# A change to a kernel

A Trainium2 kernel in Tile. Each change is traced through the code before it is run; then its result is given, and at the end why.

## The inputs

From the reference program:

~~~python
D_MODEL = 1024
BATCH = 1
SEQ = 512
DEPTH = 2
POOL_WIDTH = D_MODEL // 4
POOL_WINDOWS = (2, 4, 8, 16)
POOL_GROUPS = len(POOL_WINDOWS)
POOL_GROUP_DIM = POOL_WIDTH // POOL_GROUPS
CONV_WIDTH = D_MODEL // 4
CONV_K = 3
HEAD_DIM = 64
ATTN_HEADS = 8
ATTN_WIDTH = ATTN_HEADS * HEAD_DIM
ROPE_DIM = HEAD_DIM // 4
ROPE_THETA = 500000.0
MOBA_BLOCK = 256
MOBA_TOPK = 3
Q_CHUNK = 32
N_BRANCH = 3
IN_WIDTH = POOL_WIDTH + 3 * CONV_WIDTH + 3 * ATTN_WIDTH + N_BRANCH * D_MODEL
D_FF = -(-8 * D_MODEL // (3 * 256)) * 256
EPS = 1e-6
NEG = -1e30
POS_OFFSET_MAX = 1024
kernel_name = "hybrid_pool_conv_moba_adaln_block"
_drawn_inputs = setup_inputs
def setup_inputs(seed: int = 0) -> dict:
    key = jax.random.key(seed)
    ks = jax.random.split(key, 24)
    L = DEPTH
    def nrm(k, shape, fan_in, gain=1.0):
        return gain * fan_in ** -0.5 * jax.random.normal(k, shape, jnp.float32)
    def gain_init(k, shape):
        return 1.0 + 0.1 * jax.random.normal(k, shape, jnp.float32)
    x = jax.random.normal(ks[0], (BATCH, SEQ, D_MODEL), jnp.float32)
    c = jax.random.normal(ks[1], (BATCH, D_MODEL), jnp.float32)
    positions = (jnp.arange(SEQ, dtype=jnp.int32)[None, :]
                 + jax.random.randint(ks[2], (BATCH, 1), 0, POS_OFFSET_MAX, dtype=jnp.int32))
    return {
        "x": x,
        "c": c,
        "positions": positions,
        "norm1_w": gain_init(ks[3], (L, D_MODEL)),
        "norm2_w": gain_init(ks[4], (L, D_MODEL)),
        "w_ada": nrm(ks[5], (L, D_MODEL, 6 * D_MODEL), D_MODEL, 0.5),
        "b_ada": 0.02 * jax.random.normal(ks[6], (L, 6 * D_MODEL), jnp.float32),
        "w_in": nrm(ks[7], (L, D_MODEL, IN_WIDTH), D_MODEL),
        "pool_w": nrm(ks[8], (L, POOL_GROUPS, POOL_GROUP_DIM, POOL_GROUP_DIM), POOL_GROUP_DIM),
        "pool_scale": gain_init(ks[9], (L, POOL_WIDTH)),
        "conv_w": nrm(ks[10], (L, CONV_K, CONV_WIDTH), CONV_K),
        "q_norm_w": gain_init(ks[11], (L, HEAD_DIM)),
        "k_norm_w": gain_init(ks[12], (L, HEAD_DIM)),
        "p_pool": nrm(ks[13], (L, POOL_WIDTH, D_MODEL), POOL_WIDTH),
        "p_conv": nrm(ks[14], (L, CONV_WIDTH, D_MODEL), CONV_WIDTH),
        "p_attn": nrm(ks[15], (L, ATTN_WIDTH, D_MODEL), ATTN_WIDTH),
        "w_out": nrm(ks[16], (L, D_MODEL, D_MODEL), D_MODEL),
        "w_gate": nrm(ks[17], (L, D_MODEL, D_FF), D_MODEL),
        "w_up": nrm(ks[18], (L, D_MODEL, D_FF), D_MODEL),
        "w_down": nrm(ks[19], (L, D_FF, D_MODEL), D_FF),
    }
def setup_inputs(seed=0):
    import zlib
    import numpy as np
    out = dict(_drawn_inputs(seed))
    spreads = {}
    factors = {'q_norm_w': 8.0, 'k_norm_w': 8.0}
    for name, (base, spread) in spreads.items():
        noise = np.random.default_rng([zlib.crc32(name.encode()), seed]).standard_normal(out[name].shape)
        drawn = base * np.exp(spread * noise) if base else spread * noise
        out[name] = __import__('jax').numpy.asarray(drawn.astype(out[name].dtype))
    for name, factor in factors.items():
        out[name] = (out[name] * factor).astype(out[name].dtype)
    return out
~~~

## The kernel

This version passes the check below. Parts that the changes do not touch are left out, as marked.

~~~python
import math
from collections import deque
from contextlib import ExitStack, nullcontext
import numpy as np
import concourse.bass as bass
import concourse.tile as tile
from concourse import mybir
from concourse._compat import with_exitstack
from concourse.masks import make_identity
F32 = mybir.dt.float32
F32R = mybir.dt.float32r
BF16 = mybir.dt.bfloat16
I32 = mybir.dt.int32
AF = mybir.ActivationFunctionType
ALU = mybir.AluOpType
AX = mybir.AxisListType
PSUM = bass.MemoryType.PSUM
P = 128
D = 1024
S = 512
L = 2
KT = D // P
HEADS = 8
HD = 64
PAIRS = HEADS // 2
TT = S // P
ROPE = HD // 4
HALF = ROPE // 2
THETA = 500000.0
WINDOWS = (2, 4, 8, 16)
NWIN = max(WINDOWS)
BLOCK = 256
DFF = 2816
NF = DFF // P
EPS = 1e-6
NEG = -1e30
SCALE = 1.0 / math.sqrt(HD)
C_BLOCKS = 8
FH = NF // 2
FA = 3
PARTS = ((3, 1, 1), (0, 0, 3), (0, 0, 2), (0, 0, 3))
SUMS_AHEAD = 4
DOTS = (8, 8, 2, 0)
RAW, BIG = 3, 46
C_N1, C_N2, C_ADA, C_PS, C_CW = 0, 8, 16, 64, 66
C_QK = 72
NCOL = 74
SH1, SC1, G1, SH2, SC2, G2 = range(6)
TWO_PI = 2.0 * math.pi
# ... lines 50 to 52 left out
ROUND = 1.5 * 2.0**23
PI_SAFE = 3.1415925
WARM = 9
# ... lines 56 to 59 left out
def hybrid_trunk(ctx, tc, xT, ws, ada, cols, pool_w, qk_w, crow, pos, con, out):
    nc = tc.nc
    V, A, T = nc.vector, nc.scalar, nc.tensor
    const = ctx.enter_context(tc.tile_pool(name="const", bufs=1))
    big = ctx.enter_context(tc.tile_pool(name="big", bufs=BIG))
    wp = ctx.enter_context(tc.tile_pool(name="wp", bufs=4))
    work = ctx.enter_context(tc.tile_pool(name="work", bufs=2))
    small = ctx.enter_context(tc.tile_pool(name="small", bufs=4))
    psum = ctx.enter_context(tc.tile_pool(name="psum", bufs=4, space=PSUM))
    uid = [0]
    def nm(s):
        uid[0] += 1
        return f"{s}{uid[0]}"
    def bigt(dt=F32R):
        return big.tile([P, S], dt, tag="big", name=nm("big"))
    def tmp():
        return work.tile([P, S], F32, tag="tmp", name=nm("tmp"), bufs=5)
    def ps_mm():
        return psum.tile([P, S], F32, tag="mm", name=nm("mm"), bufs=4)
    def ps_pair():
        return psum.tile([P, 2, S], F32, tag="pair", name=nm("pair"), bufs=2)
    def w4(shape, dt=F32):
        return work.tile(shape, dt, tag="w4", name=nm("w4"), bufs=6)
    def sm(shape, dt=F32, tag="sm", bufs=8):
        return small.tile(shape, dt, tag=tag, name=nm(tag), bufs=bufs)
    f32 = lambda ap: ap.bitcast(F32)
    TICK = 4 * S
# ... lines 87 to 90 left out
    def run_bulk(amount):
        credit[0] = min(credit[0] + amount, 4.0)
        while bulk and credit[0] >= 0:
            cost, fn = bulk.popleft()
            credit[0] -= cost
            fn()
    def flush_bulk():
        while bulk:
            bulk.popleft()[1]()
    def tick():
        for f in list(fibers):
            f[0] -= 1
            if f[0] <= 0:
                n = next(f[1], None)
                if n is None:
                    fibers.remove(f)
                else:
                    f[0] = n
        run_bulk(bulk_rate[0])
    def drain():
        while fibers:
            tick()
    def matmul(*a, **k):
        tc.keep_in_program_order(T.matmul(*a, **k))
    def pin(ins):
        return tc.keep_in_program_order(ins)
    def transpose(*a):
        tc.keep_in_program_order(T.transpose(*a))
    def mm3(o, lhs, rhs, start, stop, main=True, **more):
        matmul(o, lhs[0], rhs[0], start=start, stop=False, **more)
        matmul(o, lhs[0], rhs[1], start=False, stop=False, **more)
        matmul(o, lhs[1], rhs[0], start=False, stop=stop, **more)
        if main:
            clock[0] += o.shape[-1]
            if clock[0] >= TICK:
                clock[0] -= TICK
                tick()
    def cut(pair, *ix):
        return pair[0][ix], pair[1][ix]
    def table(func, after):
        A.activation(sm([P, 1], tag="tab", bufs=1), after, func)
    blank = const.tile([P, 1], F32, name="blank")
    V.memset(blank, 0.0)
    table(AF.Silu, blank)
    x = [const.tile([P, S], F32, name=f"x{k}") for k in range(KT)]
    colt = const.tile([P, L, NCOL], F32, name="colt")
    cont = const.tile([P, con.shape[1]], F32, name="cont")
    qkw = const.tile([P, L, 2, ROPE], F32, name="qkw")
    post = const.tile([P, TT], I32, name="post")
    csil = const.tile([P, D], F32, name="csil")
# ... lines 141 to 146 left out
    INVC = [cont[:, 4:4 + NWIN], cont[:, 4 + NWIN:4 + 2 * NWIN]]
    FREQ = cont[:, 4 + 2 * NWIN:4 + 2 * NWIN + HALF]
    ident = const.tile([P, P], F32, name="ident")
    make_identity(nc, ident)
    ones_r = const.tile([P, P], F32R, name="ones")
    ones = f32(ones_r)
    nc.gpsimd.memset(ones, 1.0)
    mask = const.tile([P, P], F32, name="mask")
    nc.gpsimd.memset(mask, 0.0)
    nc.gpsimd.affine_select(out=mask, in_=mask, compare_op=ALU.is_ge, fill=NEG,
                            base=0, pattern=[[-1, P]], channel_multiplier=1)
    epst = const.tile([P, 1], F32, name="epst")
# ... lines 159 to 161 left out
    for blocks in _plan():
        for i, b in enumerate(blocks):
            place[b] = (off, len(blocks), i)
        off += len(blocks) * P * P
    def runs(l, blocks):
        i = 0
        while i < len(blocks):
            off, n, at = place[blocks[i]]
            j = i + 1
            while j < len(blocks) and place[blocks[j]] == (off, n, at + j - i):
                j += 1
            src = ws[l, off:off + n * P * P].rearrange("(p f) -> p f", p=P)
            yield i, j - i, src[:, at * P:(at + j - i) * P]
            i = j
    def fetch(tile, l, blocks):
        for i, n, src in runs(l, blocks):
            nc.sync.dma_start(tile[:, i:i + n].rearrange("p b n -> p (b n)"), src)
    HK = KT // 2
    class Sums:
        def __init__(self, l, m, j):
            self.l, self.m, self.j = l, m, j
        def blocks(self, kk, jj):
            return [(self.m, kk * HK + c, self.j + jj) for c in range(HK)]
        def source(self, kk, jj):
            (_, n, src), = runs(self.l, self.blocks(kk, jj))
            return src
        def begin(self):
            self.s12, self.s43 = w4([P, 2, HK * P]), w4([P, 2, HK * P])
            targets = ((self.s12[:, 0], (1, 1)), (self.s43[:, 1], (0, 0)))
            for dst, _ in targets:
                nc.gpsimd.dma_start(dst, self.source(0, 1))
            for dst, other in targets:
                nc.gpsimd.dma_start(dst, self.source(*other), accum_op=ALU.add)
        def first(self):
            raw = rawt()
            fetch(raw, self.l, self.blocks(0, 0) + self.blocks(1, 0))
            flat = raw.rearrange("p (g b) n -> p g (b n)", g=2)
            pin(V.tensor_add(self.s12[:, 1], self.s12[:, 0], flat[:, 0]))
            pin(V.tensor_add(self.s43[:, 0], self.s12[:, 1], flat[:, 1]))
            return split_w(raw, C_BLOCKS)
        def sums(self, which):
            t = (self.s12, self.s43)[which]
            return split_w(t.rearrange("p g (b n) -> p (g b) n", n=P), C_BLOCKS)
    class GateUp:
        SUBS = 7
        def __init__(self, l, j):
            self.l, self.pair = l, [Sums(l, m, j) for m in ("gate", "up")]
        def begin(self):
            for s in self.pair:
                s.begin()
        def load(self, sub):
            if sub < 2:
                return self.pair[sub].first()
            if sub < 6:
                return self.pair[sub % 2].sums(sub // 2 - 1)
            raw = rawt()
            fetch(raw, self.l, self.pair[0].blocks(1, 1) + self.pair[1].blocks(1, 1))
            return split_w(raw, C_BLOCKS)
    def feed_forward():
        column = lambda m, n: [(m, k, n) for k in range(KT)]
        j0 = 0
        for along, single, pairs in PARTS:
            if along:
                yield from ([(m, k, j0 + j) for m in ("gate", "up") for j in range(along)] for k in range(KT))
            j = j0 + along
            for _ in range(single):
                yield from (column("gate", j), column("up", j))
                j += 1
            for _ in range(pairs):
                yield j
                j += 2
            down = [("down", k, n) for n in range(KT) for k in range(j0, j)]
            yield from (down[i:i + C_BLOCKS] for i in range(0, len(down), C_BLOCKS))
            j0 = j
    items = []
    for l in range(L):
        first_part = [b for b in _plan() if b[0][0] not in ("gate", "up", "down")]
        for blocks in first_part + list(feed_forward()):
            if isinstance(blocks, int):
# ... lines 241 to 244 left out
    at = [0, 0]
    loaded = deque()
    hold, dots_after, last_split, scaled = [None], [None], [None], [None]
    def rawt():
        return wp.tile([P, C_BLOCKS, P], F32, tag="raw", name=nm("raw"), bufs=RAW)
    def split_w(raw, n):
        hi = wp.tile([P, C_BLOCKS, P], F32R, tag="whi", name=nm("whi"), bufs=5)
        A.activation(hi[:, :n], raw[:, :n], AF.Copy)
        lo = wp.tile([P, C_BLOCKS, P], F32R, tag="wlo", name=nm("wlo"), bufs=5)
        with tc.issue_after(hold[0].ins) if hold[0] is not None else nullcontext():
            ins = V.tensor_sub(lo[:, :n], raw[:, :n], f32(hi)[:, :n])
        pin(ins)
        return hi, lo
    split_after, last_hi = [None], [None]
    fetch_after = [None]
    def load_w():
        while at[1] < min(at[0] + 1 + SUMS_AHEAD, len(items)):
            sums, sub = items[at[1]]
            if sums is not None and sub == 0:
                sums.begin()
            at[1] += 1
        sums, what = items[at[0]]
        at[0] += 1
        if sums is not None:
            return sums.load(what)
        l, blocks = what
        raw = rawt()
        with tc.issue_after(fetch_after[0].ins) if fetch_after[0] is not None else nullcontext():
            fetch(raw, l, blocks)
        with tc.issue_after(split_after[0].ins) if split_after[0] is not None else nullcontext():
            return split_w(raw, len(blocks))
    ahead_now = [4]
    def next_w(ahead=None):
        ahead = ahead_now[0] if ahead is None else ahead
        while at[0] < len(items) and len(loaded) <= ahead:
            loaded.append(load_w())
        return loaded.popleft()
    def wblk(w, b):
        return w[0][:, b, :], w[1][:, b, :]
    def wrow(w, b0):
        return (w[0][:, b0:b0 + 4, :].rearrange("p b n -> p (b n)"),
                w[1][:, b0:b0 + 4, :].rearrange("p b n -> p (b n)"))
    mod = [const.tile([P, 6, KT], F32, name=f"mod{l}") for l in range(L)]
    amod = [[const.tile([P, KT], F32, name=f"am{l}{i}") for i in range(2)] for l in range(L)]
    def fold_scale(l, i, j0, j1):
        part = SC1 if i == 0 else SC2
        nw = colt[:, l, (C_N1 if i == 0 else C_N2) + j0:(C_N1 if i == 0 else C_N2) + j1]
        V.scalar_tensor_tensor(amod[l][i][:, j0:j1], mod[l][:, part, j0:j1], 1.0, nw,
                               op0=ALU.add, op1=ALU.mult)
    def ada_dot(aw, l, part, j):
        return V.scalar_tensor_tensor(aw, aw, 1.0, csil, op0=ALU.mult, op1=ALU.mult,
                                      accum_out=mod[l][:, part, j:j + 1])
    def issued_after(ins):
        return tc.issue_after(ins.ins) if ins is not None else nullcontext()
    def ada_first_load(j, after=None, parts=(SC1, SH1)):
        tiles = {}
        for part in parts:
            tiles[part] = w4([P, D])
            with issued_after(after):
                nc.sync.dma_start(tiles[part], ada[0, part, j])
        return tiles
    first_dots = {}
    abias = const.tile([P, KT], F32, name="abias")
    minus = const.tile([P, KT], F32, name="minus")
    def ada_first(j, tiles, part):
        first_dots[j, part] = pin(ada_dot(tiles[part], 0, part, j))
        m = mod[0][:, part, j:j + 1]
        if part == SC1:
            ins = A.activation(amod[0][0][:, j:j + 1], m, AF.Identity, scale=minus[:, j:j + 1],
                               bias=abias[:, j:j + 1])
        else:
            ins = A.activation(m, m, AF.Identity, bias=colt[:, 0, C_ADA + part * KT + j:C_ADA + part * KT + j + 1])
        if j == 0:
            pin(ins)
    def ada_step(l, part, j, early):
        aw = wp.tile([P, D], F32, tag="raw", name=nm("raw"), bufs=RAW) if early else w4([P, D])
        nc.sync.dma_start(aw, ada[l, part, j])
        with tc.issue_after(dots_after[0].ins) if dots_after[0] is not None else nullcontext():
            ins = ada_dot(aw, l, part, j)
        pin(ins)
    def ada_end(l, part):
        m = mod[l][:, part]
        V.tensor_add(m, m, colt[:, l, C_ADA + part * KT:C_ADA + (part + 1) * KT])
        if part in (SC1, SC2):
            fold_scale(l, 0 if part == SC1 else 1, 0, KT)
        if part == G1:
            V.tensor_scalar(m, m, 0.5, None, op0=ALU.mult)
    def ada_tasks(l, parts, early=False):
        out = []
        for part in parts:
            for j in range(KT):
                out.append((1.2, lambda part=part, j=j: ada_step(l, part, j, early)))
            out.append((0.2, lambda part=part: ada_end(l, part)))
        return out
    cosc = const.tile([P, TT, ROPE], F32, name="cosc")
    sins = const.tile([P, TT, ROPE], F32, name="sins")
    def rotary():
        posf = const.tile([P, TT], F32, name="posf")
        pin(V.tensor_copy(posf, post))
        ang = const.tile([P, TT, HALF], F32, name="ang")
        pin(V.tensor_mul(ang, posf.unsqueeze(2).to_broadcast([P, TT, HALF]),
                     FREQ.unsqueeze(1).to_broadcast([P, TT, HALF])))
        for which in range(2):
            y = sm([P, TT, HALF], tag="rope", bufs=4)
            pin(V.tensor_scalar(y, ang, 1.0 / TWO_PI, 0.25 * which, op0=ALU.mult, op1=ALU.add))
            pin(V.tensor_scalar(y, y, ROUND, ROUND, op0=ALU.add, op1=ALU.subtract))
            r = sm([P, TT, HALF], tag="rope", bufs=4)
            pin(V.scalar_tensor_tensor(r, y, -RED1, ang, op0=ALU.mult, op1=ALU.add))
            pin(V.scalar_tensor_tensor(r, y, -RED2, r, op0=ALU.mult, op1=ALU.add))
            pin(V.scalar_tensor_tensor(r, y, -RED3, r, op0=ALU.mult, op1=ALU.add))
            pin(V.tensor_scalar(r, r, 0.5 * math.pi * which, PI_SAFE, op0=ALU.add, op1=ALU.min))
            pin(V.tensor_scalar(r, r, -PI_SAFE, None, op0=ALU.max))
            dst = (sins, cosc)[which]
            pin(A.activation(dst[:, :, :HALF], r, AF.Sin))
            pin(V.tensor_copy(dst[:, :, HALF:], dst[:, :, :HALF]))
    class Norm:
        def __init__(self, one=False):
            self.one = one
            self.low = []
            self.acc = bigt(F32)
            self.last = bigt(F32)
            self.sums = [(bigt(), bigt()) for _ in range(1 if one else 2)]
            self.rstd = bigt(F32)
            self.hi = [bigt() for _ in range(KT)]
            self.lo = [bigt() for _ in range(KT)]
        def add(self, k, lo, hi):
            if k == 0:
                A.activation(self.acc[:, lo:hi], x[k][:, lo:hi], AF.Square)
            elif k < KT - 1:
                sq = tmp()
                A.activation(sq[:, lo:hi], x[k][:, lo:hi], AF.Square)
                V.tensor_add(self.acc[:, lo:hi], self.acc[:, lo:hi], sq[:, lo:hi])
                if k == KT - 2 and not self.one:
                    self.split(0, self.acc[:, lo:hi], lo, hi)
            elif self.one:
                c = slice(lo, hi)
                pin(V.tensor_mul(self.last[:, c], x[k][:, c], x[k][:, c]))
                pin(V.tensor_add(self.acc[:, c], self.acc[:, c], self.last[:, c]))
                self.split(0, self.acc[:, c], lo, hi)
            else:
                c = slice(lo, hi)
                A.activation(self.sums[1][0][:, c], x[k][:, c], AF.Square)
                pin(V.tensor_mul(self.last[:, c], x[k][:, c], x[k][:, c]))
                pin(V.tensor_sub(self.sums[1][1][:, c], self.last[:, c], f32(self.sums[1][0])[:, c]))
        def split(self, i, src, lo, hi):
            c = slice(lo, hi)
            A.activation(self.sums[i][0][:, c], src, AF.Copy)
            V.tensor_sub(self.sums[i][1][:, c], src, f32(self.sums[i][0])[:, c])
        def stat(self, lo, hi, bank):
            parts = [t for s in self.sums for t in s]
            for n, t in enumerate(parts):
                matmul(bank[:, lo:hi], ones_r, t[:, lo:hi], start=(n == 0), stop=(n == len(parts) - 1))
            self.newton(lo, hi, bank)
        def newton(self, lo, hi, bank):
            n = hi - lo
            ss = bank[:, lo:hi]
            y, t = tmp(), tmp()
            A.activation(y[:, :n], ss, AF.Abs_reciprocal_sqrt, bias=epst, scale=1.0 / D)
            V.scalar_tensor_tensor(t[:, :n], ss, D * EPS, y[:, :n], op0=ALU.add, op1=ALU.mult)
            V.scalar_tensor_tensor(t[:, :n], t[:, :n], -0.5 / D, y[:, :n], op0=ALU.mult, op1=ALU.mult)
            V.scalar_tensor_tensor(self.rstd[:, lo:hi], t[:, :n], 1.5, y[:, :n],
                                   op0=ALU.add, op1=ALU.mult)
            self.y = y
        def apply(self, l, i, k, lo, hi):
            a = amod[l][i][:, k:k + 1]
            sh = mod[l][:, SH1 if i == 0 else SH2, k:k + 1]
            t = tmp()
            behind = self.low[-2] if lo > 0 and k == 2 else None
            with tc.issue_after(behind.ins) if behind is not None else nullcontext():
                ins = V.scalar_tensor_tensor(t[:, lo:hi], x[k][:, lo:hi], a, self.rstd[:, lo:hi],
                                             op0=ALU.mult, op1=ALU.mult)
            if k == 0:
                scaled[0] = ins
            A.activation(self.hi[k][:, lo:hi], t[:, lo:hi], AF.Identity, bias=sh)
            ins = V.scalar_tensor_tensor(self.lo[k][:, lo:hi], t[:, lo:hi], sh,
                                         f32(self.hi[k])[:, lo:hi], op0=ALU.add, op1=ALU.subtract)
            self.low.append(ins)
            if i == 1:
                A.activation(self.h[k][:, lo:hi], t[:, lo:hi], AF.Identity, bias=sh)
            return ins
        def first_scaled(self, k):
            self.t = tmp()
            pin(V.scalar_tensor_tensor(self.t, x[k], amod[0][0][:, k:k + 1], self.rstd,
                                       op0=ALU.mult, op1=ALU.mult))
        def first_hi(self, k):
            last_hi[0] = A.activation(self.hi[k], self.t, AF.Identity, bias=mod[0][:, SH1, k:k + 1])
        def first_lo(self, k):
            pin(V.scalar_tensor_tensor(self.lo[k], self.t, mod[0][:, SH1, k:k + 1], f32(self.hi[k]),
                                       op0=ALU.add, op1=ALU.subtract))
        def k(self, k):
            return self.hi[k], self.lo[k]
    def split_from(src, scale=None):
        hi, lo = bigt(), bigt()
        if scale is None:
            A.activation(hi, src, AF.Copy)
            last_split[0] = V.tensor_sub(lo, src, f32(hi))
        else:
            A.activation(hi, src, AF.Copy, scale=scale)
            V.scalar_tensor_tensor(lo, src, scale, f32(hi), op0=ALU.mult, op1=ALU.subtract)
        return hi, lo
    def second(nrm, l, i, bank):
        hold[0] = None
        nrm.stat(BLOCK, S, bank)
        for k, lo, hi in HALVES[3:]:
            nrm.apply(l, i, k, lo, hi)
        loaded.append(load_w())
        for k, lo, hi in REST:
            nrm.apply(l, i, k, lo, hi)
    HALVES = [(k, h * BLOCK, (h + 1) * BLOCK) for h in range(2) for k in range(3)]
    REST = [(k, 0, S) for k in range(3, KT)]
    def rsqrt_small(ss, shape, n):
        v, y, t = sm(shape, tag="rq", bufs=3), sm(shape, tag="rq", bufs=3), sm(shape, tag="rq", bufs=3)
        V.tensor_scalar(v, ss, 1.0 / n, EPS, op0=ALU.mult, op1=ALU.add)
        yi = y.bitcast(I32)
        V.tensor_scalar(yi, v.bitcast(I32), 1, None, op0=ALU.arith_shift_right)
        V.tensor_scalar(yi, yi, -1.0, float(0x5F3759DF), op0=ALU.mult, op1=ALU.add)
        for _ in range(4):
            V.tensor_mul(t, v, y)
            V.scalar_tensor_tensor(t, t, -0.5, y, op0=ALU.mult, op1=ALU.mult)
            V.scalar_tensor_tensor(y, t, 1.5, y, op0=ALU.add, op1=ALU.mult)
        return y
    def qk_evac(which, qk, ss, t, src):
        A.activation(qk[t][:, which], src.rearrange("p (h d) -> p h d", d=HD), AF.Copy)
        sq = tmp()
        A.activation(sq, src, AF.Square)
        V.tensor_reduce(ss[:, t, which, :], sq.rearrange("p (h d) -> p h d", d=HD), axis=AX.X, op=ALU.add)
    def rope_tables(l):
        wc, wsn = sm([P, TT, 2, ROPE], tag="rtab", bufs=2), sm([P, TT, 2, ROPE], tag="rtab", bufs=2)
        for o, src in ((wc, cosc), (wsn, sins)):
            V.tensor_mul(o, src.unsqueeze(2).to_broadcast([P, TT, 2, ROPE]),
                         qkw[:, l].unsqueeze(1).to_broadcast([P, TT, 2, ROPE]))
        return wc, wsn
    def rope(qk, t, wc, wsn):
        shape = [P, 2, HEADS, ROPE]
        r = tmp()
        rot = r[:, :2 * P].rearrange("p (w h d) -> p w h d", h=HEADS, d=ROPE)
        crs = r[:, 2 * P:].rearrange("p (w h d) -> p w h d", h=HEADS, d=ROPE)
        q = qk[t][:, :, :, 0:ROPE]
        V.tensor_mul(rot, q, wc[:, t].unsqueeze(2).to_broadcast(shape))
        V.tensor_mul(crs, q, wsn[:, t].unsqueeze(2).to_broadcast(shape))
        V.tensor_sub(q[:, :, :, 0:HALF], rot[:, :, :, 0:HALF], crs[:, :, :, HALF:ROPE])
        V.tensor_add(q[:, :, :, HALF:ROPE], rot[:, :, :, HALF:ROPE], crs[:, :, :, 0:HALF])
    def to_features(l, qk, which, hp):
        pt = ps_mm()
        for t in range(TT):
            transpose(pt[:, t * P:(t + 1) * P],
                      qk[t][:, which, 2 * hp:2 * hp + 2, :].rearrange("p h d -> p (h d)"), ident)
        return split_from(pt, scale=colt[:, l, C_QK + which:C_QK + which + 1])
    GAP = (2, 3, 3, 3)
    WAIT = (2, 3, 3, 2)
    first_two, last_one = {}, {}
    def unit(hp, i, q, k, v, y, nrq, prq):
        w = P * (i + 1)
        def scores(o, i, n):
            for z, (qa, ka) in enumerate(((0, 0), (0, 1), (1, 0))):
                for a in range(2):
                    r = slice(a * HD, (a + 1) * HD)
                    matmul(o[:, a], q[qa][r, i * P:(i + 1) * P], k[ka][r, :n], start=(z == 0), stop=(z == 2))
        if i == 0:
            s = first_two[hp] = ps_pair()
            for u in range(2):
                scores(s[:, :, u * BLOCK:(u + 1) * BLOCK], u, BLOCK)
            diag = s.rearrange("p a (g c) -> p a g c", c=P)[:, :, 0:TT:TT - 1]
            V.tensor_add(diag, diag, mask.unsqueeze(1).unsqueeze(1).to_broadcast([P, 2, 2, P]))
        elif i == 1:
            s = first_two.pop(hp)[:, :, BLOCK:]
        elif i == 2:
            s, last_one[hp] = ps_pair(), ps_pair()
            for u, o in ((2, s), (3, last_one[hp])):
                scores(o[:, :, :(u + 1) * P], u, (u + 1) * P)
        else:
            s = last_one.pop(hp)
        cell = lambda: sm([P, 2], tag="asm", bufs=16)
        nsc, sc = nrq[:, i, 2 * hp:2 * hp + 2], prq[:, i, 2 * hp:2 * hp + 2]
        m, nb, den = cell(), cell(), cell()
        pr = [tmp() for _ in range(2)]
        if w <= BLOCK:
            V.tensor_reduce(m, s[:, :, :w], axis=AX.X, op=ALU.max)
            V.tensor_mul(nb, m, nsc)
            for a in range(2):
                A.activation(pr[a][:, :w], s[:, a, :w], AF.Exp, bias=nb[:, a:a + 1],
                             scale=sc[:, a:a + 1], accum_out=den[:, a:a + 1])
        else:
            past, own, diag = s[:, :, :BLOCK], s[:, :, BLOCK:w], s[:, :, i * P:w]
            gs, under, mp, nbp, d2 = cell(), cell(), cell(), cell(), cell()
            V.tensor_reduce(gs, past, axis=AX.X, op=ALU.add)
            V.tensor_reduce(mp, past, axis=AX.X, op=ALU.max)
            V.tensor_mul(under, gs, sc)
            V.tensor_scalar(under, under, NEG * BLOCK * SCALE, None, op0=ALU.is_lt)
            V.tensor_add(diag, diag, mask.unsqueeze(1).to_broadcast([P, 2, P]))
            V.scalar_tensor_tensor(mp, under, NEG, mp, op0=ALU.mult, op1=ALU.add)
            V.tensor_reduce(m, own, axis=AX.X, op=ALU.max)
            V.tensor_max(m, m, mp)
            V.tensor_mul(nb, m, nsc)
            V.scalar_tensor_tensor(nbp, under, NEG, nb, op0=ALU.mult, op1=ALU.add)
            if i == TT - 1:
                yield 1
            for a in range(2):
                A.activation(pr[a][:, BLOCK:w], own[:, a], AF.Exp, bias=nb[:, a:a + 1],
                             scale=sc[:, a:a + 1], accum_out=den[:, a:a + 1])
            for a in range(2):
                A.activation(pr[a][:, :BLOCK], past[:, a], AF.Exp, bias=nbp[:, a:a + 1],
                             scale=sc[:, a:a + 1], accum_out=d2[:, a:a + 1])
            V.tensor_add(den, den, d2)
        V.reciprocal(den, den)
        for a in range(2):
            V.tensor_scalar(pr[a][:, :w], pr[a][:, :w], den[:, a:a + 1], None, op0=ALU.mult)
        yield WAIT[i]
        pt = [None] * 2
        for aa in ([0, 1],) if i < 2 else ([0], [1]):
            n = len(aa)
            tp = ps_mm().rearrange("p (j a q) -> p j a q", a=n, q=P)[:, :i + 1]
            for a in aa:
                for j in range(i + 1):
                    transpose(tp[:, j, a - aa[0], :], pr[a][:, j * P:(j + 1) * P], ident)
            both = w4([P, i + 1, n, 2, P], F32R)
            A.activation(both[:, :, :, 0], tp, AF.Copy)
            V.tensor_sub(both[:, :, :, 1], tp, f32(both)[:, :, :, 0])
            for a in aa:
                pt[a] = both[:, :, a - aa[0]]
        yield 2
        po = (s[:, 0] if i >= 2 else ps_mm()).rearrange("p (a h q) -> p a h q", a=2, h=2)
        for a in range(2):
            for j in range(i + 1):
                matmul(po[:, a].rearrange("p h q -> p (h q)"), v[hp // 2][j][:, hp % 2 * 2 + a].rearrange("p h d -> p (h d)"),
                       pt[a][:, j].rearrange("p h q -> p (h q)"), start=(j == 0), stop=(j == i))
        c = slice(i * P, (i + 1) * P)
        t = tmp()
        part, total = t[:HD, :2 * P].rearrange("p (a q) -> p a q", a=2), t[:, 2 * P:3 * P]
        A.activation(part, po[HD:, :, 0], AF.Copy)
        V.tensor_add(part, part, po[:HD, :, 1])
        for a in range(2):
            V.tensor_add(total[a * HD:(a + 1) * HD], part[:, a], po[:HD, a, 0])
        if i == 1:
            yield 1
        A.activation(y[0][:, c], total, AF.Copy)
        V.tensor_sub(y[1][:, c], total, f32(y[0])[:, c])
    def start(gen):
        n = next(gen, None)
        if n is not None:
            fibers.append([n, gen])
    def attention(l, qk, v, nrq, prq, y_attn):
        for hp in range(PAIRS):
            q = to_features(l, qk, 0, hp)
            yield 1
            k = to_features(l, qk, 1, hp)
            y = bigt(), bigt()
            y_attn.append(y)
            yield 2
            for i in range(TT):
                start(unit(hp, i, q, k, v, y, nrq, prq))
                if i < TT - 1:
                    yield GAP[i]
            yield 1
    scratch = ps_pair()
    norm = Norm()
    rows = [ps_mm(), ps_mm()]
    for i in range(WARM):
        if i == 5:
            transpose(scratch[:, 0, :KT], c8, ident[:KT, :KT])
            A.activation(ccol, scratch[:, 0, :KT], AF.Silu)
            table(AF.Abs_reciprocal_sqrt, ccol[:, 0:1])
        if i == 6:
            for j in range(KT):
                transpose(rows[j // 4][:, j % 4 * P:(j % 4 + 1) * P], ccol[:, j:j + 1].to_broadcast([P, P]), ident)
        matmul(scratch[:, 1, :P], ones, ones, start=True, stop=True)
    first = [ada_first_load(0, None, (SC1,))]
    step = []
    pin(V.tensor_scalar(minus, colt[:, 0, C_N1:C_N1 + KT], -1.0, None, op0=ALU.mult))
    pin(V.scalar_tensor_tensor(abias, colt[:, 0, C_ADA + SC1 * KT:C_ADA + (SC1 + 1) * KT], 1.0,
                               minus, op0=ALU.add, op1=ALU.mult))
    sq = [bigt(F32) for _ in range(KT)]
    for k in range(KT):
        if k == 0 or (k % 2 == 1 and k < KT - 1):
            step.append(pin(V.tensor_mul(sq[k], x[k], x[k])))
        else:
            if k in (2, 4):
                h = k // 2 - 1
                pin(A.activation(csil[:, h * S:(h + 1) * S], rows[h], AF.Copy))
            pin(A.activation(sq[k], x[k], AF.Square))
        if k % 2 == 1:
            step.append(pin(V.tensor_add(sq[k], sq[k - 1], sq[k])))
            matmul(scratch[:, 0], ones, sq[k], start=(k == 1), stop=(k == KT - 1))
    first[0].update(ada_first_load(0, step[3], (SH1,)))
    idle = ps_mm()
    for _ in range(WARM2):
        matmul(idle[:, :P], ones, ones, start=True, stop=True)
    y, y2, t = bigt(F32), bigt(F32), bigt(F32)
    A.activation(y, scratch[:, 0], AF.Abs_reciprocal_sqrt, bias=epst, scale=1.0 / D)
    split_after[0] = A.activation(y2, y, AF.Square, scale=(0.5 / D) ** 0.5)
    ada_first(0, first[0], SC1)
    ada_first(0, first[0], SH1)
    pin(V.scalar_tensor_tensor(t, scratch[:, 0], D * EPS, y2, op0=ALU.add, op1=ALU.mult))
    pin(V.scalar_tensor_tensor(norm.rstd, t, 1.5, y, op0=ALU.subtract, op1=ALU.mult))
    norm.first_scaled(0)
    norm.first_hi(0)
    fetch_after[0] = step[4]
    loaded.append(load_w())
    split_after[0] = last_hi[0]
# ... lines 644 to 658 left out
    for l in range(L):
        col = lambda c, n=1: colt[:, l, c:c + n]
        pair_a, pair_b = ps_pair(), scratch
        q_ps = [ps_mm(), pair_a[:, 0], pair_a[:, 1], pair_b[:, 0]]
        f_ps = [ps_mm(), ps_mm(), ps_mm()]
        held = {}
        for n, (k, lo, hi) in enumerate([(k, 0, S) for k in range(KT)] if l == 0 else HALVES + REST):
            if l == 0:
                if k + 3 < KT:
# ... lines 668 to 676 left out
                if k + 2 < KT:
                    norm.first_lo(k + 2)
            if k not in held:
                held[k] = next_w(0 if l == 0 else (2, 1)[n] if n < 2 else None)
            if l > 0 and n == 3:
                bulk.extend(later)
                bulk_rate[0] = 0.75
            w = held[k]
            h = norm.k(k)
            for t in range(lo // P, hi // P):
                if (l > 0, n, t) == (True, 1, 1):
                    second(norm, l, 0, bank)
                mm3(q_ps[t], cut(h, slice(None), slice(t * P, (t + 1) * P)), wrow(w, 0), k == 0, k == KT - 1)
            for z in range(3):
                mm3(f_ps[z][:, lo:hi], wblk(w, 4 + z), cut(h, slice(None), slice(lo, hi)),
                    k == 0 and lo == 0, k == KT - 1)
        del held
        qk = [w4([P, 2, HEADS, HD]) for _ in range(TT)]
        ss = sm([P, TT, 2, HEADS], tag="ssq", bufs=1)
        for t in range(TT):
            qk_evac(0, qk, ss, t, q_ps[t])
        def feature_tile(o, w):
            for k in range(KT):
                mm3(o, wblk(w, k), norm.k(k), k == 0, k == KT - 1)
        def wide():
            pr = ps_pair()
            groups = [ps_mm(), ps_mm(), pr[:, 0], pr[:, 1]]
            for c in range(4):
                w = next_w()
                order = [(kk, t) for kk in range(2) for t in range(TT)]
                for kk, t in sorted(order, key=lambda o: o[1]) if c == 3 else order:
                    k = 2 * c + kk
                    mm3(groups[t], cut(norm.k(k), slice(None), slice(t * P, (t + 1) * P)),
                        wrow(w, 4 * kk), k == 0, k == KT - 1)
            return groups
        pw = {}
        def pool_weights():
            pwr = tmp()[:, :2 * P].rearrange("p (g n) -> p g n", n=P)
            nc.gpsimd.memset(pwr, 0.0)
            for g in range(4):
                r = slice((g % 2) * HD, (g % 2 + 1) * HD)
                nc.sync.dma_start(pwr[r, g // 2, r], pool_w[l, g])
            pw["h"] = work.tile([P, 2, P], F32R, tag="pwh", name=nm("pwh"), bufs=1)
            pw["l"] = work.tile([P, 2, P], F32R, tag="pwl", name=nm("pwl"), bufs=1)
            pin(A.activation(pw["h"], pwr, AF.Copy))
            pin(V.tensor_sub(pw["l"], pwr, f32(pw["h"])))
        pooled = {}
        def pool_chain(j, src):
# ... lines 725 to 727 left out
            def step(shift):
                a_, b_ = cur[0], bigt(F32)
                V.tensor_copy(b_[:, :shift], a_[:, :shift])
                if (j, shift) in ((0, 2), (1, 8)):
                    V.scalar_tensor_tensor(b_[:, shift:], a_[:, :S - shift], M4 if j == 0 else M16,
                                           a_[:, shift:], op0=ALU.mult, op1=ALU.add)
                else:
                    V.tensor_add(b_[:, shift:], a_[:, :S - shift], a_[:, shift:])
                cur[0] = b_
            def finish():
                s_, po = cur[0], tmp()
                V.scalar_tensor_tensor(po[:, NWIN:], s_[:, NWIN:], INV[:, j:j + 1], u[:, NWIN:],
                                       op0=ALU.mult, op1=ALU.subtract)
                V.tensor_mul(po[:, :NWIN], s_[:, :NWIN], INVC[j])
                V.tensor_sub(po[:, :NWIN], po[:, :NWIN], u[:, :NWIN])
                pooled[j] = split_from(po)
            for shift in ((1, 2) if j == 0 else (1, 2, 4, 8)):
                bulk.append((0.6, lambda shift=shift: step(shift)))
            bulk.append((1.5, finish))
        cv = {}
        def conv_chain(j, z):
            def go():
                c = bigt(F32)
                cv[j] = c
                A.activation(c, z, AF.Copy, scale=col(C_CW + 2 * 2 + j))
                for shift, w in ((1, C_CW + 2), (2, C_CW)):
                    V.scalar_tensor_tensor(c[:, shift:], z[:, :S - shift], col(w + j), c[:, shift:],
                                           op0=ALU.mult, op1=ALU.add)
            bulk.append((1.3, go))
# ... lines 757 to 765 left out
        for j in range(2):
            if j == 1:
                pu = ps_mm()
                feature_tile(pu, next_w())
                uc[1] = bigt(F32)
                A.activation(uc[1], pu, AF.Copy)
            pc = ps_mm()
            feature_tile(pc, next_w())
            flush_bulk()
# ... lines 775 to 781 left out
        k_ps = wide()
        for t in range(TT):
            qk_evac(1, qk, ss, t, k_ps[t])
        flush_bulk()
        y_pool, y_conv = [], []
        wc, wsn = rope_tables(l)
        rs = []
        nrq, prq = sm([P, TT, HEADS], tag="nrq", bufs=2), sm([P, TT, HEADS], tag="nrq", bufs=2)
        def rstds():
            y = rsqrt_small(ss, [P, TT, 2, HEADS], HD)
            rs.append(y)
            V.tensor_scalar(nrq, y[:, :, 0], -SCALE, None, op0=ALU.mult)
            V.tensor_scalar(prq, y[:, :, 0], SCALE, None, op0=ALU.mult)
        def scale_k(t):
            V.tensor_mul(qk[t][:, 1], qk[t][:, 1], rs[0][:, t, 1].unsqueeze(2).to_broadcast([P, HEADS, HD]))
        bulk.append((1.6, rstds))
        for t in range(TT):
            bulk.append((1.5, lambda t=t: (scale_k(t), rope(qk, t, wc, wsn))))
        bulk.extend(gains[4:])
        v_ps = wide()
        v = [[bigt().rearrange("p (n h d) -> p n h d", n=4, h=2) for _ in range(TT)] for _ in range(2)]
        for t in range(TT):
            for half in range(2):
                src = v_ps[t][:, half * BLOCK:(half + 1) * BLOCK].rearrange("p (n d) -> p n d", d=HD)
                o = v[half][t]
                A.activation(o[:, :, 0], src, AF.Copy)
                V.tensor_sub(o[:, :, 1], src, f32(o)[:, :, 0])
        flush_bulk()
        m01, y_attn = [], []
        fibers.append([3, attention(l, qk, v, nrq, prq, y_attn)])
        for j in range(2):
            pb = ps_mm()
            feature_tile(pb, next_w())
            V.tensor_mul(cv[j], pb, cv[j])
            y_conv.append(split_from(cv[j]))
            pp = ps_mm()
            mm3(pp, (pw["h"][:, j, :], pw["l"][:, j, :]), pooled[j], True, True)
            y_pool.append(split_from(pp, scale=col(C_PS + j)))
# ... lines 820 to 823 left out
        def gate():
            g = ps_mm()
            feature_tile(g, next_w())
            sg = bigt(F32)
            A.activation(sg, g, AF.Tanh, scale=0.5)
            return sg
        def gated(sg, branch):
            V.scalar_tensor_tensor(sg, sg, 1.0, branch, op0=ALU.add, op1=ALU.mult)
        pcw = None
        for j in range(KT):
# ... lines 834 to 836 left out
            b0 = 4 * (j % 2)
            p1, p2 = ps_mm(), ps_mm()
            for z in range(2):
                mm3(p1, wblk(pcw, b0 + z), y_pool[z], z == 0, z == 1)
# ... lines 841 to 849 left out
        for step, j in GATE2:
# ... lines 851 to 855 left out
            if j % 2 == 0:
                aw_ = next_w()
            p1 = ps_mm()
            for z in range(PAIRS):
                mm3(p1, wblk(aw_, 4 * (j % 2) + z), y_attn[z], z == 0, z == PAIRS - 1)
            t = sg2.pop(j)
            gated(t, p1)
            V.tensor_add(t, t, m01[j])
            merged.append(split_from(t))
        flush_bulk()
        def residual(k, src, lo, hi, part):
            V.scalar_tensor_tensor(x[k][:, lo:hi], src, mod[l][:, part, k:k + 1], x[k][:, lo:hi],
                                   op0=ALU.mult, op1=ALU.add)
        def tail(src_of, wblk_of, part, nk, nrm, last, lead=None, halved=2):
            for n in range(KT - halved):
                if n == KT - halved - 1:
                    flush_bulk()
                o = ps_mm()
                for k in range(nk):
                    mm3(o, wblk_of(n, k), src_of(k), k == 0, k == nk - 1)
                residual(n, o, 0, S, part)
                if nrm is not None:
                    nrm.add(n, 0, S)
                if last:
                    nc.sync.dma_start(out[n * P:(n + 1) * P, :], x[n])
            for h in range(2):
                c = slice(h * BLOCK, (h + 1) * BLOCK)
                for n in range(KT - halved, KT):
                    o = ps_mm()
                    for k in range(nk):
                        if nrm is not None and (h, n, k) == ((1, KT - 2, nk // 2) if halved == 2
                                                             else (1, KT - halved + 1, 2)):
                            lead[0]()
                        mm3(o[:, :BLOCK], wblk_of(n, k), cut(src_of(k), slice(None), c), k == 0, k == nk - 1)
                    wait = hold[0] is not None and halved == 2 and (h, n) == (1, KT - halved)
                    with tc.issue_after(scaled[0].ins) if wait else nullcontext():
                        residual(n, o[:, :BLOCK], h * BLOCK, (h + 1) * BLOCK, part)
                    if nrm is not None:
                        nrm.add(n, h * BLOCK, (h + 1) * BLOCK)
                        if (h, n) == (1, KT - 2 if halved == 2 else KT - halved + 1):
# ... lines 896 to 898 left out
        class Blocks:
            def __init__(self, per, few=2):
                self.per, self.few, self.w = per, few, {}
            def __call__(self, n, k):
                b = n * self.per + k
                c = b // C_BLOCKS
                if c not in self.w:
                    self.w[c] = next_w(2 if n >= KT - self.few else None)
                return wblk(self.w[c], b % C_BLOCKS)
        def lead(nrm, ll, i, bank):
            def go():
                nrm.stat(0, BLOCK, bank)
                rest(slice(0, 1))
            def rest(which=slice(1, 3)):
                for k, lo, hi in HALVES[which]:
                    hold[0] = nrm.apply(ll, i, k, lo, hi)
            return go, rest
# ... lines 916 to 920 left out
        table(AF.Abs_reciprocal_sqrt, t[:, 0:1])
        bank = ps_pair()[:, 0]
        tail(lambda k: merged[k], Blocks(KT), G1, KT, n2, False, lead(n2, l, 1, bank))
        norm = n2
        pair_a = ps_pair()
        f_ps = [ps_mm(), ps_mm(), pair_a[:, 0], pair_a[:, 1], ps_mm(), ps_mm()]
        def glu(g, u):
            t = tmp()
            A.activation(t, g, AF.Silu)
            V.tensor_mul(t, u, t)
            act.append(split_from(t))
        forms = []
        def make_forms(c):
# ... lines 934 to 941 left out
            (a, al), (b, bl) = split_from(one), split_from(two)
            first, later = slice(0, BLOCK), slice(BLOCK, S)
            k1, k2 = norm.k(c), norm.k(HK + c)
            forms.append({"B11": cut(k1, slice(None), first), "B21": cut(k2, slice(None), first),
                          "B22": cut(k2, slice(None), later),
                          "T3": (a[:, first], al[:, first]), "R1": (a[:, later], al[:, later]),
                          "-V": (b[:, first], bl[:, first]), "T4": (b[:, later], bl[:, later])})
        def group(o, w, g, name, start):
            for c in range(HK):
                mm3(o, wblk(w, 4 * g + c), forms[c][name], start and c == 0, c == HK - 1,
                    skip_group_check=not start)
        def glu_pair(last):
            both = range(2)
            e = [ps_pair()[:, 0, :BLOCK] for _ in both]
            a, c = [None] * 2, [None] * 2
            one, two = [None] * 2, [None] * 2
            w = [next_w() for _ in both]
            for z in both:
                group(e[z], w[z], 1, "B21", True)
            for z in both:
                a[z], one[z] = ps_mm()[:, :BLOCK], tmp()
                group(a[z], w[z], 0, "B11", True)
                C11 = one[z][:, :BLOCK]
                A.activation(C11, a[z], AF.Copy)
                V.tensor_add(C11, C11, e[z])
            w = [next_w() for _ in both]
            for z in both:
                c[z], two[z] = ps_mm()[:, :BLOCK], tmp()
                group(c[z], w[z], 0, "R1", True)
                A.activation(two[z][:, BLOCK:], c[z], AF.Copy)
            for z in both:
                group(a[z], w[z], 1, "-V", False)
                A.activation(one[z][:, BLOCK:], a[z], AF.Copy)
            w = [next_w(2 if last else None) for _ in both]
            for z in both:
                group(c[z], w[z], 0, "B22", False)
                C12 = one[z][:, BLOCK:]
                V.tensor_add(C12, C12, c[z])
            for z in both:
                group(a[z], w[z], 1, "T3", False)
                m22 = two[z][:, BLOCK:]
# ... lines 983 to 985 left out
            w = next_w(2 if last else None)
            for z in both:
                group(a[z], w, z, "T4", False)
            (g1, u1), (g2, u2) = one, two
# ... lines 990 to 1057 left out
def _blocks(w):
    k, n = w.shape
    return w.reshape(k // P, P, n // P, P).transpose(0, 2, 1, 3)
# ... lines 1061 to 1086 left out
def _stream(**w):
    w = {m: _blocks(v) for m, v in w.items()}
    return np.concatenate([np.stack([w[m][k, n] for m, k, n in chunk], axis=1).reshape(-1)
                           for chunk in _plan()])
def _columns(v):
    return np.asarray(v).reshape(-1, P).T
def _constants():
    con = np.zeros((P, 4 + 2 * NWIN + HALF), np.float32)
    for j in range(2):
        for p in range(P):
            w = WINDOWS[2 * j + p // HD]
            con[p, j] = 1.0 / w
            con[p, 4 + j * NWIN:4 + (j + 1) * NWIN] = 1.0 / np.minimum(np.arange(NWIN) + 1, w)
    con[:, 2] = np.arange(P) >= HD
    con[:, 3] = np.arange(P) >= HD
    con[:, 4 + 2 * NWIN:] = np.float32(THETA) ** (-np.arange(0, ROPE, 2, dtype=np.float32) / ROPE)
    return con
def _qk_columns(w):
    v = np.concatenate([np.ones(ROPE, np.float32), w[ROPE:]])
    return np.concatenate([v, v])[:, None]
# ... lines 1107 to 1123 left out
def kernel(**inputs):
    import concourse.bacc as bacc
    from concourse.bass_utils import run_bass_kernel_spmd
    arrays = _layout({k: np.asarray(v) for k, v in inputs.items()})
    nc = bacc.Bacc("TRN2", target_bir_lowering=False, num_devices=1)
    args = {k: nc.dram_tensor(f"in_{k}", v.shape, mybir.dt.from_np(v.dtype), kind="ExternalInput").ap()
            for k, v in arrays.items()}
    out = nc.dram_tensor("out_0", (D, S), F32, kind="ExternalOutput").ap()
    with tile.TileContext(nc) as tc:
        hybrid_trunk(tc, out=out, **args)
    r = run_bass_kernel_spmd(nc, [{f"in_{k}": v for k, v in arrays.items()}], core_ids=[0])
    return np.ascontiguousarray(r.results[0]["out_0"].T).reshape(1, S, D)
~~~

## The check

Each version is built for the chip and then run in the instruction-level simulator with its race detector on. The run must end, and the outputs must be finite and agree with the reference within bounds. A version can fail by a data race, a semaphore race, a deadlock, NaN or inf, wrong values, a read of memory that it has not written, or a refusal by the build. The simulator fills memory that was never written with NaN and refuses most reads of bytes that still belong to an earlier tile. Tile gives a tile its slot at its first write; tiles of one tag take their slots in the order in which the code first writes them, while other ready work may be reordered; a deadlock over slots is found when the kernel is built.

## Change 1, to the kernel above

~~~diff
--- before.py
+++ after.py
@@ -490,30 +490,38 @@
             transpose(pt[:, t * P:(t + 1) * P],
                       qk[t][:, which, 2 * hp:2 * hp + 2, :].rearrange("p h d -> p (h d)"), ident)
         return split_from(pt, scale=colt[:, l, C_QK + which:C_QK + which + 1])
-    GAP = (2, 3, 3, 3)
+    ORDER = (1, 0, 2, 3)
+    GAP = (2, 3, 3)
     WAIT = (2, 3, 3, 2)
-    first_two, last_one = {}, {}
+    banks = {}
+    def all_scores(hp, q, k):
+        far, near, short = ps_pair(), ps_pair(), ps_mm().rearrange("p (a n) -> p a n", a=2)
+        place_of = {0: near[:, :, 3 * P:], 1: short, 2: near[:, :, :3 * P], 3: far}
+        streams = []
+        for a, order in enumerate(((1, 0, 2, 3), (2, 1, 0, 3))):
+            r = slice(a * HD, (a + 1) * HD)
+            streams.append(deque((place_of[i][:, a], q[qa][r, i * P:(i + 1) * P], k[ka][r, :(i + 1) * P], z)
+                                 for i in order for z, (qa, ka) in enumerate(((0, 0), (0, 1), (1, 0)))))
+        done = [0, 0]
+        while any(streams):
+            a = 0 if not streams[1] or (streams[0] and done[0] <= done[1]) else 1
+            o, lhs, rhs, z = streams[a].popleft()
+            matmul(o, lhs, rhs, start=(z == 0), stop=(z == 2))
+            done[a] += o.shape[-1]
+        for i in range(TT):
+            banks[hp, i] = near if i == 2 else place_of[i]
+        banks[hp] = near
     def unit(hp, i, q, k, v, y, nrq, prq):
         w = P * (i + 1)
-        def scores(o, i, n):
-            for z, (qa, ka) in enumerate(((0, 0), (0, 1), (1, 0))):
-                for a in range(2):
-                    r = slice(a * HD, (a + 1) * HD)
-                    matmul(o[:, a], q[qa][r, i * P:(i + 1) * P], k[ka][r, :n], start=(z == 0), stop=(z == 2))
+        if i == ORDER[0]:
+            all_scores(hp, q, k)
+        s = banks.pop((hp, i))
         if i == 0:
-            s = first_two[hp] = ps_pair()
-            for u in range(2):
-                scores(s[:, :, u * BLOCK:(u + 1) * BLOCK], u, BLOCK)
-            diag = s.rearrange("p a (g c) -> p a g c", c=P)[:, :, 0:TT:TT - 1]
-            V.tensor_add(diag, diag, mask.unsqueeze(1).unsqueeze(1).to_broadcast([P, 2, 2, P]))
-        elif i == 1:
-            s = first_two.pop(hp)[:, :, BLOCK:]
-        elif i == 2:
-            s, last_one[hp] = ps_pair(), ps_pair()
-            for u, o in ((2, s), (3, last_one[hp])):
-                scores(o[:, :, :(u + 1) * P], u, (u + 1) * P)
-        else:
-            s = last_one.pop(hp)
+            near = banks.pop(hp).rearrange("p a (g c) -> p a g c", c=P)[:, :, 2:]
+            V.tensor_add(near, near, mask.unsqueeze(1).unsqueeze(1).to_broadcast([P, 2, 2, P]))
+        elif i != 2:
+            diag = s[:, :, i * P:]
+            V.tensor_add(diag, diag, mask.unsqueeze(1).to_broadcast([P, 2, P]))
         cell = lambda: sm([P, 2], tag="asm", bufs=16)
         nsc, sc = nrq[:, i, 2 * hp:2 * hp + 2], prq[:, i, 2 * hp:2 * hp + 2]
         m, nb, den = cell(), cell(), cell()
@@ -525,13 +533,12 @@
                 A.activation(pr[a][:, :w], s[:, a, :w], AF.Exp, bias=nb[:, a:a + 1],
                              scale=sc[:, a:a + 1], accum_out=den[:, a:a + 1])
         else:
-            past, own, diag = s[:, :, :BLOCK], s[:, :, BLOCK:w], s[:, :, i * P:w]
+            past, own = s[:, :, :BLOCK], s[:, :, BLOCK:w]
             gs, under, mp, nbp, d2 = cell(), cell(), cell(), cell(), cell()
             V.tensor_reduce(gs, past, axis=AX.X, op=ALU.add)
             V.tensor_reduce(mp, past, axis=AX.X, op=ALU.max)
             V.tensor_mul(under, gs, sc)
             V.tensor_scalar(under, under, NEG * BLOCK * SCALE, None, op0=ALU.is_lt)
-            V.tensor_add(diag, diag, mask.unsqueeze(1).to_broadcast([P, 2, P]))
             V.scalar_tensor_tensor(mp, under, NEG, mp, op0=ALU.mult, op1=ALU.add)
             V.tensor_reduce(m, own, axis=AX.X, op=ALU.max)
             V.tensor_max(m, m, mp)
@@ -591,10 +598,10 @@
             y = bigt(), bigt()
             y_attn.append(y)
             yield 2
-            for i in range(TT):
+            for n, i in enumerate(ORDER):
                 start(unit(hp, i, q, k, v, y, nrq, prq))
-                if i < TT - 1:
-                    yield GAP[i]
+                if n < TT - 1:
+                    yield GAP[n]
             yield 1
     scratch = ps_pair()
     norm = Norm()
~~~

### Trace

1. The diff in order.
 - Constants: `ORDER = (1, 0, 2, 3)` is added, `GAP` drops its unused fourth entry, and `WAIT` is unchanged.
 - `banks` replaces `first_two` and `last_one`.
 - `all_scores` takes two "pair" tiles, `far` and `near` (two banks each), and one "mm" tile, `short`, viewed as [128, 2, 256]. It issues 24 pinned matmuls.
 - `unit` fetches `s` from `banks`. Unit 0 masks chunks 2 and 3 of `near`; units 1 and 3 mask their own last 128 columns.
 - The diagonal mask is removed from the wide branch.
 - `attention` walks `ORDER` and yields `GAP[n]`.

2. Shapes. Unit 0 is in `near[:, :, 384:512]` (128 columns), unit 1 fills `short` (256), unit 2 is in `near[:, :, :384]`, and unit 3 is in `far` (512). Each matches `k[ka][r, :(i + 1) * P]`. The operands are F32R in SBUF, as before, and each matmul output stays inside one bank. These accesses are legal.

3. Does `short` suffer a collision? `a=0` uses SBUF rows 0-63 and `a=1` rows 64-127, which are different row tiles, and both write one bank. The Trainium skill's PSUM page says that row tiles must not write one bank at the same time. Running the loop:
 - a0 short (256), a1 unit 2 (384), a0 short (512), a1 unit 2 (768), a0 short (768).
 - Tie at 768, so a0 unit 0 (896), a1 unit 2 (1152), a0 unit 0 (1024), a0 unit 0 (1152).
 - Tie at 1152, so a0 unit 2 (1536), then a1 short (1408).

 Between the last a0 write of `short` and the first a1 write stand three 128-column matmuls and the start of a fourth, all on a0's rows. The TensorE page has matmuls start and end in program order, so a1's write begins after a0's rows have moved on by three matmuls. No overlap is found.

4. Do the accumulation bits survive? In `short`, a0's three passes all issue before a1's `start=True`. In `near`, bank `a` belongs to one stream, which finishes one unit before opening the next: 0 then 2 for a0, and 2 then 0 for a1. A later start clears bits, not finished data. `far` has one group per bank. The sums hold.

5. Are the masks right? Unit 0's `near` view takes `[:, :, 2:]` of four chunks: columns 256-383 are unit 2's diagonal and 384-511 are unit 0's. Unit 1's diagonal is `short[:, :, 128:]` and unit 3's is `far[:, :, 384:]`. Unit 2 skips the add, and it starts after unit 0, so the code order gives it a masked `own`. `past` covers columns 0-255, untouched by any mask, so the gate `under` keeps its meaning.

6. Names and keys. `banks[hp, 0..3]` and `banks[hp]` are set by unit 1, the first in `ORDER`, and each is popped once. For unit 2 the entry is the full `near`, so `s[:, 0]` has the 512 columns that `po` needs. That overwrites unit 0's scores only after unit 0's Exp in code order, and Tile orders that reuse.

7. Lifetimes of the pair slots. `ps_pair` has `bufs=2`, so `near` and `far` take both slots together. `near` lives until unit 2's `po` reads and `far` until unit 3's, because `po = (s[:, 0] if i >= 2 else ps_mm())` lies in them. Question: are both free when the next head pair calls `all_scores`?

8. Ticks. Let T be the tick at which `attention` emits q for one `hp`.
 - T+1: k, then `yield 2`.
 - T+3: unit 1 and `all_scores`, then GAP 2.
 - T+5: unit 0, then GAP 3.
 - T+8: unit 2, then GAP 3.
 - T+11: unit 3, no GAP, then the closing `yield 1`.
 - T+12: q of `hp+1`; T+13: its k; T+15: its unit 1, hence its `all_scores`.

 Unit 2, started at T+8, yields `WAIT[2]` = 3, transposes at T+11, yields 2, and emits `po` at T+13. Unit 3, started at T+11, does `yield 1` at `if i == TT - 1`, emits its Exps at T+12, yields `WAIT[3]` = 2, transposes at T+14, yields 2, and emits `po` at T+16. `start` appends a fiber that the current tick's `list(fibers)` copy does not visit, so its count begins on the next tick. `matmul` and `transpose` call no `tick`, so nothing advances inside these steps.

9. The consequence at T+15. `all_scores` of `hp+1` writes a new `near` and a new `far`. The old `near` had its last use emitted at T+13, so one slot can come free. The old `far` is still to be written by unit 3's `po` matmul and read by the adds after it, all emitted at T+16. The second new pair therefore needs a slot released only after that matmul and its readers.

10. Can the `po` matmul go ahead of the blocked score matmul? Every matmul passes through `tc.keep_in_program_order(T.matmul(*a, **k))`. The score matmuls of T+15 are earlier in TensorE's pinned order than the `po` matmuls of T+16. So the new `far` waits for the old `far`'s release, the release waits for the `po` matmul, and that waits behind the new `far`'s matmul. This is a cycle. Which new pair is written first does not matter, since two are needed and only one is free.

11. Did the removed code avoid it? The old unit 0 at T+15 took a single pair, `first_two`, in the slot that unit 2 gave up at T+13. The other two pairs were asked for only at the next T+8, that is T+20 of the old count, after unit 3's `po` at T+16. Taking both pairs at the first unit removed that margin.

12. Could left-out lines save it? The lines around the gate loops are partly left out, but they can change only how often `tick` runs, not the relative counts above. Other users of "pair" could only take slots away. The "mm" tile `short` is read entirely at unit 1's start and frees soon, so it adds no second cycle.

13. Weighing. The mask regrouping, the accumulation bits and the row-tile interleave hold. The slot cycle arises at the first change of head pair, in layer 0, on every schedule that respects the pinned TensorE order. It would be met while the kernel is built, before any value is computed. The forecast is a deadlock over the pair slots.

Verdict before the run: it deadlocks (chance of passing: 5 in 100).

### Result

The version deadlocked.

~~~text
DeadlockException: Deadlock detected!
Tile whi359_1789 (needed by I-1790, InstActivation from kernel.py::252) is waiting for a slot of tag 'whi' of pool 'wp' (bufs=5); all of that tag's slots are held by whi278_1410, whi297_1486, whi321_1585, whi335_1659, whi352_1750.
Tile pair342_1700 (needed by I-1721, InstMatmult from kernel.py::114) is waiting for a slot of tag 'pair' of pool 'psum' (bufs=2); all of that tag's slots are held by pair249_1279, pair343_1701.
Tile raw394_1949 (needed by I-1950, InstDMACopy from kernel.py::178) is waiting for a slot of tag 'raw' of pool 'wp' (bufs=3); all of that tag's slots are held by raw358_1787, raw370_1841, raw375_1859.
If the tiles on a line above must be live at the same time, raise bufs= for their tag or give some of them another tag.
  line 1139, in kernel: with tile.TileContext(nc) as tc:
~~~

## Trying a fix

Steps 9 and 10 found it: `pair342_1700` is the new `far`, `pair343_1701` the new `near`, `pair249_1279` likely the old `far`; I-1721 is the 19th score matmul, `far`'s first. Unit 3's `po` must leave `far`; the `whi` and `raw` lines follow.

~~~diff
--- before.py
+++ after.py
@@ -571,5 +571,5 @@
                 pt[a] = both[:, :, a - aa[0]]
         yield 2
-        po = (s[:, 0] if i >= 2 else ps_mm()).rearrange("p (a h q) -> p a h q", a=2, h=2)
+        po = (s[:, 0] if i == 2 else ps_mm()).rearrange("p (a h q) -> p a h q", a=2, h=2)
         for a in range(2):
             for j in range(i + 1):
~~~

The last use of `far` becomes unit 3's Exps, emitted at T+12, and `near` ends at T+13, so both slots can be free at T+15. The new cost is one "mm" tile at T+16, filled and read in one step as in units 0 and 1; with two gate tiles open it makes three of four. Left-out lines or a second fault could still upset this, but a pass is likely. Chance of passing: 82 in 100.

The patched version failed with a data race.

~~~text
PsumBankConflict: PSUM bank conflict (core 0): PE WRITE(mm251_1281) and the earlier PE WRITE(mm251_1281) both use PSUM bank 7, partitions 0-31, and nothing orders them: the earlier instruction is PE instruction #558 and engine PE is only synchronized with PE instructions through #529. PSUM collision: two Tensor Engine matmuls from different row tiles (stationary operands at SBUF partitions 0 and 64, tiling mode 64x128) write the same PSUM bank quadrant (partitions 0-127 and 0-127) without ordering. The PE array runs different row tiles of one tiling mode concurrently; on trn2 this is NRT error 1004 (PSUM_COLLISION) at 4 or more fp32 columns per matmul and silently wrong sums at 1-2 columns. Order the two with a semaphore wait, or put them on different banks. (neuron-cc's scheduler fences such pairs, in a pass concourse does not run; Tile serializes the accesses to each PSUM bank.)
[cut]
~~~

### A second try, on top of the first

The first try's deadlock is gone, since the build ended; a fault behind it now shows. `mm251_1281`, two names after `pair249_1279`, is likely the first `short`. Change 1 gives both streams that one bank. In `all_scores`, a0's three passes (stationary partition 0) come first; a1's (partition 64) follow its three unit 2 passes. PE is synchronized only through #529, the earlier write is #558, so step 3's gap of three matmuls orders nothing. `near` and `far` give each stream its own bank. A repair can use separate banks or a wait; a wait would break the interleave, so unit 1 gets one "mm" tile per stream. Its mask, maximum and Exps must follow.

~~~diff
--- before.py
+++ after.py
@@ -496,10 +496,12 @@
     banks = {}
     def all_scores(hp, q, k):
-        far, near, short = ps_pair(), ps_pair(), ps_mm().rearrange("p (a n) -> p a n", a=2)
+        far, near = ps_pair(), ps_pair()
+        short = [ps_mm().rearrange("p (o n) -> p o n", o=1)[:, :, :BLOCK] for _ in range(2)]
         place_of = {0: near[:, :, 3 * P:], 1: short, 2: near[:, :, :3 * P], 3: far}
         streams = []
         for a, order in enumerate(((1, 0, 2, 3), (2, 1, 0, 3))):
             r = slice(a * HD, (a + 1) * HD)
-            streams.append(deque((place_of[i][:, a], q[qa][r, i * P:(i + 1) * P], k[ka][r, :(i + 1) * P], z)
+            streams.append(deque((short[a][:, 0] if i == 1 else place_of[i][:, a],
+                                  q[qa][r, i * P:(i + 1) * P], k[ka][r, :(i + 1) * P], z)
                                  for i in order for z, (qa, ka) in enumerate(((0, 0), (0, 1), (1, 0)))))
         done = [0, 0]
@@ -517,7 +519,11 @@
             all_scores(hp, q, k)
         s = banks.pop((hp, i))
+        halves = s if i == 1 else [s[:, a:a + 1] for a in range(2)]
         if i == 0:
             near = banks.pop(hp).rearrange("p a (g c) -> p a g c", c=P)[:, :, 2:]
             V.tensor_add(near, near, mask.unsqueeze(1).unsqueeze(1).to_broadcast([P, 2, 2, P]))
+        elif i == 1:
+            for o in halves:
+                V.tensor_add(o[:, 0, P:], o[:, 0, P:], mask)
         elif i != 2:
             diag = s[:, :, i * P:]
@@ -528,8 +534,9 @@
         pr = [tmp() for _ in range(2)]
         if w <= BLOCK:
-            V.tensor_reduce(m, s[:, :, :w], axis=AX.X, op=ALU.max)
+            for a in range(2):
+                V.tensor_reduce(m[:, a:a + 1], halves[a][:, :, :w], axis=AX.X, op=ALU.max)
             V.tensor_mul(nb, m, nsc)
             for a in range(2):
-                A.activation(pr[a][:, :w], s[:, a, :w], AF.Exp, bias=nb[:, a:a + 1],
+                A.activation(pr[a][:, :w], halves[a][:, 0, :w], AF.Exp, bias=nb[:, a:a + 1],
                              scale=sc[:, a:a + 1], accum_out=den[:, a:a + 1])
         else:
~~~

Every score bank now belongs to one row tile, so the reported pair cannot share a bank. The cost is a second "mm" tile at T+3: with `p1` and `p2` open, all four slots are in use, and both new tiles are read within unit 1's first step. A left-out line holding a third tile would bring a deadlock, and the race may have hidden a later fault; a pass remains more likely. Chance of passing: 77 in 100.

The patched version passed the check.

The check passed, so neither the slot cycle nor a row-tile conflict remains in it; the patched version was not run on a chip. The patch cures both faults and keeps `ORDER`, the early scores and the interleave. It gives up the sharing of `short`: unit 1 holds two "mm" slots instead of one, and unit 3's `po` takes one more. That all four slots are in use with `p1` and `p2` open rests partly on left-out lines. The second try's "a wait would break the interleave" goes too far: a wait at a1's first pass of `short` would order the two writes and leave the order of issue as it is.

## Why change 1 failed

Slots: a matmul that waits for a slot must not stand, in pinned TensorE order, before the matmul whose readers free it. The rule comes from `bufs=2` and `tc.keep_in_program_order`. The old kernel took one pair, `first_two`, at the first unit and the other two only after the `po` of the previous head pair's unit 3.

Row tiles: two matmuls from different row tiles of one tiling mode may not write the same quadrant (32 partitions) of one PSUM bank unless something orders them. The Trainium skill's PSUM page gives the rule, and between the two writes of `short`, which is one tile, Tile adds nothing beyond queue order. Starting and ending in program order does not supply it: an earlier matmul can still be running when a later one starts. In the old kernel `o[:, a]` gave each row tile its own bank of a pair.

On a chip. The build stops while the instructions are being ordered, so no program exists and nothing reaches a chip.

The trace in hindsight. The forecast of a deadlock was right, and steps 8 to 10 decided it; the ticks T+11, T+13, T+15 and T+16 recount exactly. Step 3 missed a second fault, which the first try's run brought out. It quoted the right rule, then set a distance in the queue in place of an order. Its count is also false: it says "three 128-column matmuls and the start of a fourth, all on a0's rows". Five matmuls stand there: three of 128 columns and one of 384 on a0's rows, and one of 384 on a1's rows. The second try's "gap of three matmuls" repeats the false count. Step 13's claim that "the row-tile interleave" holds falls with it. Step 12 leaned partly on left-out lines. Step 13's "first change of head pair" is not stated by the message and stays likely.

To carry over. When a change makes one step take more slots of a tag at once, count in ticks when the previous holders' last matmul is emitted. If matmuls are pinned in program order, that matmul must come before the first new one that needs the slot. Give each row tile of one tiling mode its own PSUM bank, or order the writes with a wait or an explicit drain: matmuls of that mode that stand between two writes do not order them.
